# A change to a kernel

A Trainium2 kernel in raw Bass. Each change is traced through the code before it is run; then its result is given, and at the end why.

## The inputs

From the reference program:

~~~python
D_MODEL = 1024
BATCH = 1
SEQ = 256
DEPTH = 2
GRID_W = 64
CTX_LEN = 256
N_MOD = 6
NORM_EPS = 1e-6
NEG_INF = -1e30
ROPE_BASE = 10000.0
Q_BLOCK = 128
A_HEAD_DIM = 64
A_HEADS = D_MODEL // (2 * A_HEAD_DIM)
A_WIDTH = A_HEADS * A_HEAD_DIM
WIN_ROWS_MAX = 8
WIN_COLS = 16
B_WIDTH = D_MODEL // 2
B_CONV = 31
C_WIDTH = D_MODEL // 2
C_CONV = 3
D_QK_DIM = 64
D_V_DIM = 2 * D_QK_DIM
D_HEADS = D_MODEL // (4 * D_QK_DIM)
D_QK_COLS = D_HEADS * 2 * D_QK_DIM
D_WIDTH = D_HEADS * D_V_DIM
EVEN_IN = 3 * A_WIDTH + 2 * B_WIDTH
EVEN_OUT = A_WIDTH + B_WIDTH
ODD_IN = 3 * C_WIDTH + 2 * D_QK_COLS + D_WIDTH
ODD_OUT = C_WIDTH + D_WIDTH
N_GROUPS = 4
EXPERTS_PER_GROUP = 8
N_EXPERTS = N_GROUPS * EXPERTS_PER_GROUP
TOP_K = 2
D_EXPERT = D_MODEL // 4
N_EVEN = (DEPTH + 1) // 2
N_ODD = DEPTH // 2
kernel_name = "hybrid_natten_conformer_shortconv_diffattn_hmoe_dit"
_drawn_inputs = setup_inputs
def setup_inputs(seed: int = 0) -> dict:
    key = jax.random.key(seed)
    ks = iter(jax.random.split(key, 32))
    def nrm(shape, scale):
        return jax.random.normal(next(ks), shape, jnp.float32) * scale
    return {
        "x": nrm((BATCH, SEQ, D_MODEL), 1.0),
        "c": nrm((BATCH, D_MODEL), 1.0),
        "ctx": nrm((BATCH, CTX_LEN, D_MODEL), 1.0),
        "c_ctx": nrm((D_MODEL,), 1.0),
        "w_mod": nrm((DEPTH, D_MODEL, N_MOD * D_MODEL), D_MODEL ** -0.5),
        "b_mod": nrm((DEPTH, N_MOD * D_MODEL), 0.02),
        "norm_mix": 1.0 + nrm((DEPTH, D_MODEL), 0.05),
        "norm_ffn": 1.0 + nrm((DEPTH, D_MODEL), 0.05),
        "norm_final": 1.0 + nrm((D_MODEL,), 0.05),
        "even_w_in": nrm((N_EVEN, D_MODEL, EVEN_IN), D_MODEL ** -0.5),
        "even_w_out": nrm((N_EVEN, EVEN_OUT, D_MODEL), EVEN_OUT ** -0.5),
        "even_rpb": nrm((N_EVEN, A_HEADS, 2 * WIN_ROWS_MAX - 1, 2 * WIN_COLS - 1), 0.02),
        "even_dw": nrm((N_EVEN, B_CONV, B_WIDTH), B_CONV ** -0.5),
        "even_dw_b": nrm((N_EVEN, B_WIDTH), 0.01),
        "even_ln_g": 1.0 + nrm((N_EVEN, B_WIDTH), 0.05),
        "even_ln_b": nrm((N_EVEN, B_WIDTH), 0.01),
        "odd_w_in": nrm((N_ODD, D_MODEL, ODD_IN), D_MODEL ** -0.5),
        "odd_w_out": nrm((N_ODD, ODD_OUT, D_MODEL), ODD_OUT ** -0.5),
        "odd_conv": nrm((N_ODD, C_CONV, C_WIDTH), C_CONV ** -0.5),
        "odd_lambda": nrm((N_ODD, 4, D_QK_DIM), 0.1),
        "odd_subln": 1.0 + nrm((N_ODD, D_V_DIM), 0.05),
        "moe_wg": nrm((DEPTH, D_MODEL, N_GROUPS), D_MODEL ** -0.5),
        "moe_bg": nrm((DEPTH, N_GROUPS), 0.01),
        "moe_we": nrm((DEPTH, D_MODEL, N_EXPERTS), D_MODEL ** -0.5),
        "moe_be": nrm((DEPTH, N_EXPERTS), 0.01),
        "moe_w1": nrm((DEPTH, N_EXPERTS, D_MODEL, D_EXPERT), D_MODEL ** -0.5),
        "moe_w3": nrm((DEPTH, N_EXPERTS, D_MODEL, D_EXPERT), D_MODEL ** -0.5),
        "moe_w2": nrm((DEPTH, N_EXPERTS, D_EXPERT, D_MODEL), D_EXPERT ** -0.5),
    }
def setup_inputs(seed=0):
    import zlib
    import numpy as np
    out = dict(_drawn_inputs(seed))
    spreads = {}
    factors = {'even_rpb': 3.094, 'odd_subln': 2.754}
    for name, (base, spread) in spreads.items():
        noise = np.random.default_rng([zlib.crc32(name.encode()), seed]).standard_normal(out[name].shape)
        drawn = base * np.exp(spread * noise) if base else spread * noise
        out[name] = jnp.asarray(drawn.astype(out[name].dtype))
    for name, factor in factors.items():
        out[name] = (out[name] * factor).astype(out[name].dtype)
    return out
~~~

## The kernel

This version passes the check below. Parts that the changes do not touch are left out, as marked.

~~~python
from contextlib import ExitStack
import numpy as np
import concourse.bass as bass
from concourse import mybir
F32 = mybir.dt.float32
I32 = mybir.dt.int32
F16 = mybir.dt.float16
ALU = mybir.AluOpType
ACT = mybir.ActivationFunctionType
AX = mybir.AxisListType
P = 128
D = 1024
SEQ = 256
CTX = 256
TOK = SEQ + CTX
NCH = D // P
GRID_W = 64
WIN_COLS = 16
EPS = 1e-6
NEG = -1e30
A_HEADS = 8
A_DIM = 64
TAPS = 31
PAD = TAPS // 2
# ... lines 25 to 40 left out
LATENT, CONTEXT = 0, 1
# ... lines 42 to 70 left out
MOD_AFTER = {2 * m + 1: lv for m, lv in enumerate([(0, 5), (1, 0), (1, 1), (1, 3), (1, 4), (1, 5)])}
COL_AFTER = {2: (0, 3), 4: (0, 4)}
EVEN_BLOCKS = [("u", 0, 6), ("g", 0, 8), ("u", 1, 7), ("g", 1, 9), ("q", 0, 0), ("q", 1, 1),
               ("k", 0, 2), ("k", 1, 3), ("v", 0, 4), ("v", 1, 5)]
NORM_ORDER = [(1, 0, 3, 2), (3, 2, 1, 0), (1, 0, 3, 2), (1, 0), (1, 0)]
# ... lines 76 to 78 left out
def psum_plan():
    jobs = []
    def add(name, who, wide=1):
        jobs.append((name, who, wide))
    def transposed(k, *tiles):
        for t in tiles:
            for a in (0, 1):
                add(("hT", k, t, a), "act" if a else "dve")
# ... lines 87 to 93 left out
    def norm_and_logits(l, early):
# ... lines 95 to 99 left out
        add(("out", l, 0, 1), "dve")
        add(("lgT", l, 1), "act")
        for t in early + (1,):
            add(("lg", l, t), "dve")
        by_rows(l, *(early + (1,))[:1])
        transposed(k, 0)
# ... lines 106 to 117 stand in the diff
        for f in (0, 1):
            add((what, b, f), "act")
        if i in MOD_BEHIND:
            add(("mod",) + MOD_BEHIND[i], "dve")
    for n in range(UNITS):
        add(("PT", n), "act", 2)
# ... lines 124 to 129 left out
        if n in MOD_AFTER:
            add(("mod",) + MOD_AFTER[n], "dve")
        if n in COL_AFTER:
            add(("col",) + COL_AFTER[n], "dve")
    add(("OC", 3), "act")
    add(("mean",), "dve")
    add(("mod", 1, 2), "dve")
    add(("col", 1, 1), "dve")
    add(("col", 1, 0), "dve")
# ... lines 139 to 144 left out
    add(("slots", 0, 0), "dve")
    add(("slots", 0, 1), "dve")
    add(("col", 1, 4), "dve")
    add(("col", 1, 3), "dve")
    def stream(s):
# ... lines 150 to 152 left out
        for what, b, ft in CONV_WITH[k]:
            add((what, b, ft), "act" if what == "cc" else "dve")
    stream(LATENT)
    for what, s in (("dq", CONTEXT), ("dk", None)):
# ... lines 157 to 185 left out
    add(("slots", 1, 0), "dve")
    add(("slots", 1, 1), "dve")
    plan, drained, last_of_bank, at = {}, {"act": 0, "dve": 0}, {}, 0
    for n, (name, who, wide) in enumerate(jobs):
        at += at % wide
        banks = [(at + k) % BANKS for k in range(wide)]
        drained[who] += 1
        plan[name] = dict(n=n, bank=banks[0], wide=wide, full=n + 1, who=who, drained=drained[who],
                          before=[last_of_bank[b] for b in banks if b in last_of_bank])
        for b in banks:
            last_of_bank[b] = name
        at += wide
# ... lines 198 to 204 stand in the diff
    return at
EVEN_SLOTS = []
for i in range(len(EVEN_BLOCKS)):
    EVEN_SLOTS.append((("in0", i), 1))
    if i in MOD_BEHIND:
        EVEN_SLOTS.append((("mod",) + MOD_BEHIND[i], 4))
# ... lines 211 to 224 left out
def trunk(nc, A):
    plan = psum_plan()
    at = slots_before()
    ctx = ExitStack()
    with ctx:
# ... lines 230 to 234 left out
        ring = sb("ring", [P, RING, SLOT])
        RH = sb("RH", [P, 4096])
        RT = sb("RT", [P, 4096])
# ... lines 238 to 247 left out
        RM = sb("RM", [P, 2288])
        BIAS = sb("BIAS", [P, 4, 6, 64])
        PR = sb("PR", [P, 2, 512])
        chan = sb("chan", [P, 4, 40])
        cols = sb("cols", [P, 4, 2, 2, 4, 2])
        small = sb("small", [P, 256])
# ... lines 254 to 268 left out
        hT = RT[:, :].rearrange("p (c t) -> p c t", c=NCH)
# ... lines 270 to 272 left out
        PROBS = [PR[:, :, :], G[:, 0, :].rearrange("p (h k) -> p h k", h=2), G[:, 1, :].rearrange("p (h k) -> p h k", h=2)]
# ... lines 274 to 276 left out
        chan_rows = PR[:, 0, :]
        LAMROW = PR[:, 0, 0:256]
        V = RAB[:, 0:2048].rearrange("p (t d) -> p t d", t=4)
        Y = RAB[:, 2048:4096].rearrange("p (c t) -> p c t", c=4)
        DP = RAB[:, 2048:4096].rearrange("p (n k) -> p n k", n=4)
        Z = RM[:, :].rearrange("p (c s t) -> p c s t", c=4, s=2)
# ... lines 283 to 285 left out
        CU = RM[:, 0:4 * (SEQ + 2)].rearrange("p (c t) -> p c t", c=4)
        CC = RM[:, 1032:1032 + 1024].rearrange("p (c t) -> p c t", c=4)
        BIASF = BIAS[:, :, :, :].rearrange("p h j k -> p (h j k)")
        COS, SIN = BIASF[:, 0:SEQ], BIASF[:, SEQ:2 * SEQ]
# ... lines 290 to 306 left out
        sumsq = small[:, 0:20].rearrange("p (k t) -> p k t", k=5)
        root = small[:, 20:40].rearrange("p (k t) -> p k t", k=5)
        rstd = small[:, 40:60].rearrange("p (k t) -> p k t", k=5)
        eps = small[:, 60:61]
        nmax = small[:, 64:96]
        m1 = small[:, 96:97]
        m2 = small[:, 97:98]
        sums = small[:, 100:108]
        rsum = small[:, 112:116]
        lam = small[:, 116:124]
        subln = small[:, 124:125]
        sublns = small[:, 125:126]
        dss = small[:, 128:136]
# ... lines 320 to 325 stand in the diff
            names = "abcd"[:len(shape)]
            return RM[:, at:at + n].rearrange(f"p ({' '.join(names)}) -> p {' '.join(names)}",
                                              **{k: v for k, v in zip(names, shape)})
        logits = temp(0, 4, GROUPS + EXPERTS)
        chosen = RM[:, 144:208].bitcast(F16).rearrange("p (t e) -> p t e", t=4)
# ... lines 331 to 344 left out
        act_drained = sem("act_drained")
        dve_drained = sem("dve_drained")
        landed = [sem(f"landed{i}") for i in range(RING)]
        ring_free = sem("ring_free")
# ... lines 349 to 351 left out
        ld_const, ld_x, ld_ctx, ld_c, ld_bmod, ld_rows, ld_grow, ld_router, ld_lam, ld_rot, ld_final = (
            sem(n) for n in ("ld_const", "ld_x", "ld_ctx", "ld_c", "ld_bmod", "ld_rows", "ld_grow", "ld_router",
# ... lines 354 to 362 left out
        hT_latent, hT_context = sem("hT_latent"), sem("hT_context")
# ... lines 364 to 366 left out
        z_clear = sem("z_clear")
# ... lines 368 to 416 left out
        def hT_drained(eng, k):
            last = NORM_ORDER[k][-1]
            drained(eng, "hT", k, last, 0)
            drained(eng, "hT", k, last, 1)
# ... lines 421 to 424 left out
        def full(eng, *name):
            eng.wait_ge(psum_full, plan[name]["full"])
            return bank_of(name)
        def drained(eng, *name):
            job = plan[name]
            eng.wait_ge(act_drained if job["who"] == "act" else dve_drained, job["drained"])
# ... lines 431 to 443 left out
        def chained(eng, semaphore):
            count = [0]
            def step(ins, wait=True):
                count[0] += 1
                ins.then_inc(semaphore, 1)
# ... lines 449 to 454 left out
        def _(sp):
            sp.dma_start(const[:, :], A["consts"]).then_inc(ld_const, 16)
            slots_filled = [0]
            def load(halves):
# ... lines 459 to 461 left out
                for dst, src in halves(ring[:, n % RING, :]):
                    sp.dma_start(dst, src).then_inc(landed[n % RING], 16)
# ... lines 464 to 473 left out
            def modulation(l, vectors):
                for v in vectors:
                    w = A["w_mod"][l][:, D * v:D * (v + 1)]
                    for i in range(4):
                        def two_chunks(slot):
                            rows = w[512 * (i // 2):512 * (i // 2 + 1), :].rearrange("(p j) n -> p j n", j=4)
                            for r in (0, 1):
                                yield slot[:, D * r:D * (r + 1)], rows[:, 2 * (i % 2) + r, :]
                        load(two_chunks)
            def experts(l):
                base = at[f"moe{l}"]
                assert slots_filled[0] == base
                def weight(slot, landing, i, q, k):
# ... lines 487 to 489 left out
                    for a in (0, 1):
                        if k < 2:
                            src = w[:, 512 * a:512 * (a + 1), :].rearrange("e (p j) n -> p (e j n)", j=4)
                        else:
                            src = w.rearrange("e (p f) n -> p f (e n)", p=P)[:, a, :]
                        sp.dma_start(slot[:, 1024 * a:1024 * (a + 1)], src).then_inc(landing, 16)
# ... lines 496 to 528 left out
                    for q in range(PER_LOOP):
                        in_ring(i, q, 0)
                        in_ring(i, q, 1)
                        in_ring(i, q - 1, 2)
                in_ring(LAST_GROUP, PER_LOOP - 1, 2)
                slots_filled[0] += MOE_SLOTS
# ... lines 535 to 543 stand in the diff
                modulation(l, (v,))
            modulation(1, (2,))
            for b in range(4):
                columns(A["even_w_out"][0], b, rows="tiles")
            experts(0)
            for i, (_, _, b) in enumerate(ODD_BLOCKS):
                if i == 2:
                    sp.wait_ge(y_back[0], 16)
                columns(A["odd_w_in"][0], b, rows="tiles")
            for b in range(4):
                columns(A["odd_w_out"][0], b, rows="tiles")
# ... lines 555 to 557 left out
        def _(pe):
            order = iter(plan)
            used = [0]
            def open_bank(*name):
                assert next(order) == name, name
                for before in plan[name]["before"]:
                    drained(pe, *before)
                return bank_of(name)
            def close(mm):
                mm.then_inc(psum_full, 1)
            free_due = [0]
            def free(k):
                free_due[0] += k
            def freed(mm):
                if free_due[0]:
                    mm.then_inc(ring_free, free_due[0])
                    free_due[0] = 0
# ... lines 575 to 581 stand in the diff
                    if c % 2 == 0:
                        w = slot(first + c // 2).rearrange("p c n -> p (c n)").rearrange("p (r n) -> p r n", r=2)
                    for j in range(4):
                        mm = pe.matmul(bank[32 * j:32 * j + 32, 0:BLK], csilu[:, c, :], w[:, c % 2, BLK * j:BLK * (j + 1)],
                                       start=(c == 0), stop=(c == NCH - 1))
# ... lines 587 to 593 stand in the diff
                    pe.wait_ge(row_scale, 2 * l + (1 if v == 1 else 2))
                else:
                    drained(pe, "mod", l, v)
                pick = ident.rearrange("p (j k) -> p j k", j=4)[:, :, 0:2]
                for hf in (0, 1):
                    mm = pe.matmul(bank[:, 8 * hf:8 * hf + 8].rearrange("p (j s) -> p j s", j=4),
                                   modrow[:, v, P * hf:P * (hf + 1)], pick, start=True, stop=True)
                    freed(mm)
                close(mm)
            def transpose_tile(k, t):
                pe.wait_ge(x_normed, h_before[k] + NORM_ORDER[k].index(t) + 1)
                for a in (0, 1):
                    bank = open_bank("hT", k, t, a)
                    for j in range(4):
# ... lines 608 to 620 stand in the diff
                        freed(mm)
                return mm
            def by_token(bank, w, tiles, chunk_of):
                for i, t in enumerate(tiles):
                    for c in range(NCH):
                        mm = pe.matmul(bank[:, BLK * i:BLK * (i + 1)], chunk_of(c, t), w[:, c, :],
                                       start=(c == 0), stop=(c == NCH - 1))
                        if c == 0:
                            freed(mm)
                return mm
            def feature_logits(l, t):
                k = 1 + 2 * l
                for a in (0, 1):
                    drained(pe, "hT", k, t, a)
                pe.wait_ge(ld_router, 16 * 6 * (l + 1))
                bank = open_bank("lgT", l, t)
                for c in range(NCH):
                    p = 64 * (c % 2)
                    mm = pe.matmul(bank[p:p + 64, 0:P], WR[:, c, :], hT[:, c, P * t:P * (t + 1)],
                                   start=(c < 2), stop=(c >= NCH - 2))
                    freed(mm)
                close(mm)
            def token_logits(l, t):
                bank = open_bank("lg", l, t)
# ... lines 645 to 648 left out
                close(mm)
            def tile_rows(l, t):
                for a in (0, 1):
                    bank = open_bank("h2", l, t, a)
                    for j in range(4):
                        mm = pe.transpose(bank[:, P * j:P * (j + 1)], hT[:, 4 * a + j, P * t:P * (t + 1)], ident)
                        freed(mm)
                    close(mm)
# ... lines 657 to 710 left out
            def experts(l):
# ... lines 712 to 793 left out
                def used(i, q, ks):
                    first = isinstance(i, int) and i == 0
                    free(sum(not (first and (q, k) in HELD) for k in ks))
# ... lines 797 to 824 left out
                for q in range(PER_LOOP):
                    step(LAST_GROUP, q, c[q], ahead=(q < PER_LOOP - 1))
                Hd(LAST_GROUP, PER_LOOP - 1)
                Dn(LAST_GROUP, PER_LOOP - 1)
                used(LAST_GROUP, PER_LOOP - 1, (2,))
# ... lines 830 to 845 stand in the diff
                drained(pe, "q", ft // 2, ft % 2)
                drained(pe, "k", ft // 2, ft % 2)
                k0 = 0 if qt < 2 else SEQ
                for hh in (0, 1):
                    p = slice(A_DIM * hh, A_DIM * (hh + 1))
                    mm = pe.matmul(bank[:, hh, k0:TOK], QK[p, ft, P * qt:P * (qt + 1)], QK[p, 4 + ft, k0:TOK],
# ... lines 852 to 857 stand in the diff
                w = slot(at["in0", i])
                if what == "v":
                    for tp in (0, 1):
                        bank = open_bank(what, b, tp)
                        close(by_token(bank, w, (2 * tp, 2 * tp + 1), lambda c, t: hT[:, c, P * t:P * (t + 1)]))
# ... lines 863 to 869 stand in the diff
            def probs_T(n):
                bank = open_bank("PT", n)
                pe.wait_ge(probs_ready, n + 1)
                for hh in (0, 1):
                    for kt in range(0 if n % 4 < 2 else 2, 4):
                        mm = pe.transpose(bank[:, hh, P * kt:P * (kt + 1)], PROBS[n % 3][:, hh, P * kt:P * (kt + 1)], ident)
                        freed(mm)
                close(mm)
            def weighted(what, hp):
                bank = open_bank(what, hp)
# ... lines 880 to 886 left out
                for i, kt in enumerate(tiles):
                    for hh in (0, 1):
                        p, h = slice(A_DIM * hh, A_DIM * (hh + 1)), 2 * hp + hh
                        mm = pe.matmul(bank[p, 0:SEQ], V[:, kt, A_DIM * h:A_DIM * (h + 1)], probs[:, hh, i, :],
                                       start=(i == 0), stop=(kt == 3))
                close(mm)
            mods = iter(range(len(MOD_AFTER)))
            for n in range(UNITS):
# ... lines 895 to 901 left out
                if n in MOD_AFTER:
                    modulation(*MOD_AFTER[n], at["mod"] + 4 * next(mods))
# ... lines 904 to 907 left out
            pe.wait_ge(conv_step, 4 * TAPS)
# ... lines 909 to 944 left out
            def stream_T(s):
                banks = [open_bank("xT", s, i) for i in range(4)]
                for t in (2 * s + 1, 2 * s):
                    pe.wait_ge(x_normed, h_before[2] + NORM_ORDER[2].index(t) + 1)
# ... lines 949 to 980 left out
            def projected(what, b):
                w = slot(in1[what, b])
                tok = SEQ if what == "dq" else TOK
                for ft in (0, 1):
                    bank = open_bank(what, b, ft)
                    first = b == 0 and ft == 0
                    close(by_feature(bank[:, 0:tok], w, ft, hT[:, :, 0:tok],
                                     stream=(LATENT if what == "dq" else CONTEXT) if first else None))
# ... lines 989 to 1034 left out
            w = [slot(at["out1"] + b) for b in range(4)]
# ... lines 1036 to 1039 left out
            for g in (0, 1):
                bank = open_bank("DT", g)
# ... lines 1042 to 1044 left out
                close(mm)
            drained(pe, "DT", 1)
            def mixed_half(t, h):
                open_bank("out", 1, t, h)
                close(out_of(banks[t, h], dT, range(4, NCH), w, t, h))
                if t == 0:
                    free(2)
# ... lines 1052 to 1059 left out
        def _(act):
            step = chained(act, act_step)
            def drain(out, bank, func=ACT.Copy, **kw):
                act.activation(out, bank, func, **kw).then_inc(act_drained, 1)
            for s, name in ((LATENT, "c"), (CONTEXT, "c_ctx")):
                src = A[name][0] if name == "c" else A[name]
# ... lines 1066 to 1076 stand in the diff
                    act.dma_start(modrow[s:P:32, v, :], bias[v]).then_inc(ld_bias1[v], 16)
                    if v in (1, 4):
                        name = "norm_mix" if v == 1 else "norm_ffn"
                        act.dma_start(grow[s:P:32, v // 4, :],
                                      A[name][1].rearrange("(j n) -> j n", n=BLK)).then_inc(ld_bias1[v], 16)
            def store_gate(l, v):
                drained(act, "mod", l, v)
                for s in (LATENT, CONTEXT)[:2 - l]:
                    act.dma_start(gate_row[l, v][s, :].rearrange("(j n) -> j n", n=BLK),
                                  modrow[s:P:32, v, :]).then_inc(gate_stored[l, v], 16)
            def router_weights(l):
                for a in (0, 1):
                    half = slice(512 * a, 512 * (a + 1))
                    act.dma_start(WR[:, 4 * a:4 * a + 4, 0:GROUPS],
                                  A["moe_wg"][l, half, :].rearrange("(c p) n -> p c n", p=P)).then_inc(ld_router, 16)
                    act.dma_start(WR[:, 4 * a:4 * a + 4, GROUPS:GROUPS + EXPERTS],
                                  A["moe_we"][l, half, :].rearrange("(c p) n -> p c n", p=P)).then_inc(ld_router, 16)
                act.dma_start(RB[:, 0:GROUPS], A["moe_bg"][l:l + 1, :].broadcast_to([P, GROUPS])).then_inc(ld_router, 16)
                act.dma_start(RB[:, GROUPS:], A["moe_be"][l:l + 1, :].broadcast_to([P, EXPERTS])).then_inc(ld_router, 16)
            def position_bias(h):
                rpb = A["even_rpb"]
                rows, cols = rpb.shape[2:]
                for half, row in ((0, 5), (1, 4)):
                    src = bass.AP(rpb.tensor, (h * rows + row) * cols + WIN_COLS - GRID_W,
                                  [[1, GRID_W], [cols, 6], [1, GRID_W]])
                    act.dma_start(BIAS[64 * half:64 * half + 64, h % 4, :, :], src).then_inc(ld_bias[h % 4], 16)
            act.wait_ge(zeroed, 1)
            for s in (LATENT, CONTEXT):
                act.dma_start(modrow[s:P:32, :, :],
                              A["b_mod"][0].rearrange("(v j n) -> j v n", j=4, n=BLK)).then_inc(ld_bmod, 16)
                for k, name in enumerate(("norm_mix", "norm_ffn")):
                    act.dma_start(grow[s:P:32, k, :], A[name][0].rearrange("(j n) -> j n", n=BLK)).then_inc(ld_bmod, 16)
# ... lines 1109 to 1116 left out
            def norm_tile(k, i):
# ... lines 1118 to 1125 left out
                act.activation(root[:, k, t:t + 1], sumsq[:, k, t:t + 1], ACT.Sqrt,
                               scale=1.0 / D, bias=eps).then_inc(norm_root, 1)
            def squares_of(l, t, h):
# ... lines 1129 to 1135 left out
                else:
                    act.activation(root[:, 1 + 2 * l, t:t + 1], part[:, 1:2], ACT.Sqrt,
                                   scale=1.0 / D, bias=part[:, 2:3]).then_inc(norm_root, 1)
# ... lines 1139 to 1147 left out
            def combine_pair(l, first):
                tiles = TILE_ORDER[tiles_of[l]][first:first + 2]
                for t in tiles:
                    act.wait_ge(y_back[t], 16 * (l + 1))
                    act.activation(back[t][:, 0:D], back[t][:, 0:D], ACT.Identity,
                                   scale=topw[:, t, 0:1]).then_inc(y_scaled, 1)
                for i in (first, first + 1):
                    norm_tile(2 * l + 2, i)
            def stream_T(s):
                for i in (1, 3):
                    bank = full(act, "xT", s, i)
                    for r in (0, 1):
                        ins = act.activation(hT[:, 2 * i + r, SEQ * s:SEQ * (s + 1)], bank[:, SEQ * r:SEQ * (r + 1)], ACT.Identity,
                                             scale=cols[:, 2, 1, r, i, s:s + 1], bias=cols[:, 2, 0, r, i, s:s + 1])
                    ins.then_inc(act_drained, 1)
            def rows_reversed(x):
                return x.rearrange("p (r t) -> p r t", t=GRID_W)[:, :, ::-1]
            def transposed(k):
                for t in NORM_ORDER[k]:
                    bank = full(act, "hT", k, t, 1)
                    drain(hT[:, 4:8, P * t:P * (t + 1)], bank.rearrange("p (j t) -> p j t", j=4))
            def modulated(l, t):
                k, s = 1 + 2 * l, t // 2
                bank = full(act, "hT", k, t, 1)
                drained(act, "col", l, 3)
                drained(act, "col", l, 4)
                for j in range(4):
                    c = 4 + j
                    ins = act.activation(hT[:, c, P * t:P * (t + 1)], bank[:, P * j:P * (j + 1)], ACT.Identity,
                                         scale=cols[:, k, 1, c % 2, c // 2, s:s + 1], bias=cols[:, k, 0, c % 2, c // 2, s:s + 1])
                ins.then_inc(act_drained, 1)
# ... lines 1179 to 1203 left out
            def experts(l):
# ... lines 1205 to 1247 left out
                    for q in range(PER_LOOP):
                        one(i, q, c[q])
                c = extra_counts(act, l, LAST_GROUP)
                for q in range(PER_LOOP):
                    one(LAST_GROUP, q, c[q], ahead=(q < PER_LOOP - 1))
# ... lines 1253 to 1270 stand in the diff
                keys = slice(0 if n % 4 < 2 else SEQ, TOK)
                for hh in (0, 1):
                    ins = act.activation(PROBS[n % 3][:, hh, keys], bank[:, hh, keys], ACT.Exp, bias=nmax[:, 2 * n + hh:2 * n + hh + 1],
                                         accum_out=sums[:, 2 * (n % 4) + hh:2 * (n % 4) + hh + 1])
                ins.then_inc(act_drained, 1)
# ... lines 1276 to 1282 stand in the diff
                        exps(n)
                for f in (0, 1):
                    if what == "u":
                        bank = full(act, what, b, f)
                        drain(Z[:, 2 * b + f, :, PAD:PAD + SEQ], bank.rearrange("p (s t) -> p s t", s=2))
# ... lines 1288 to 1293 left out
                    elif what == "q":
                        bank = full(act, what, b, f)
                        act.activation(rows_reversed(QK[:, 2 * b + f, 0:SEQ]), bank[:, 0:SEQ].rearrange("p (r t) -> p r t", t=GRID_W),
                                       ACT.Copy, scale=A_DIM ** -0.5)
                        drain(QK[:, 2 * b + f, SEQ:TOK], bank[:, SEQ:TOK], scale=A_DIM ** -0.5)
# ... lines 1299 to 1303 left out
            def head_outputs(what, hp):
                bank = full(act, what, hp)[:, 0:SEQ]
                if what == "OL":
                    drain(rows_reversed(aT[:, hp, 0:SEQ]), bank.rearrange("p (r t) -> p r t", t=GRID_W))
                else:
                    drain(aT[:, hp, SEQ:TOK], bank)
# ... lines 1310 to 1312 left out
            act.wait_ge(conv_step, 4 * TAPS)
            for n in range(UNITS):
# ... lines 1315 to 1322 left out
                else:
                    drain(PTC[:, :, :, P * (qt - 2):P * (qt - 1)], bank[:, :, SEQ:TOK].rearrange("p h (k q) -> p h k q", k=2))
# ... lines 1325 to 1330 left out
                if n == 3:
                    drained(act, "col", 0, 3)
                    bias_row(3)
                    store_gate(0, 5)
                if n == 5:
                    drained(act, "col", 0, 4)
# ... lines 1337 to 1348 left out
            drain(SD, full(act, "var"), ACT.Sqrt, scale=1.0 / 512, bias=eps)
            for ct in range(4):
                act.wait_ge(ln_scaled, ct + 1)
                act.activation(Y[:, ct, :], Y[:, ct, :], ACT.Silu, scale=chan[:, ct, 32:33],
                               bias=chan[:, ct, 33:34]).then_inc(b_ready, 1)
# ... lines 1354 to 1363 left out
            act.dma_start(BIASF[:, 0:512], A["rotary"]).then_inc(ld_rot, 16)
            act.dma_start(LAMROW, A["odd_lambda"].rearrange("o a b -> o (a b)").broadcast_to([P, 256])).then_inc(ld_lam, 16)
# ... lines 1366 to 1374 left out
            def diff_exps(n):
                act.wait_ge(max_ready, UNITS + n + 1)
                for m in (0, 1):
                    drain(DP[:, 2 * (n % 2) + m, :], ps[:, plan["DS", n, m]["bank"], :], ACT.Exp,
                          bias=nmax[:, 2 * n + m:2 * n + m + 1], accum_out=sums[:, 2 * (n % 4) + m:2 * (n % 4) + m + 1])
            def conv_halves(n):
                for what, b, ft in CONV_WITH[n]:
                    if what == "cc":
                        drain(CC[:, 2 * b + ft, :], full(act, what, b, ft)[:, 0:SEQ])
            for b in (0, 1):
                for f in (0, 1):
                    drain(DQ[:, 2 * b + f, :], full(act, "dq", b, f)[:, 0:SEQ], scale=64 ** -0.5)
# ... lines 1387 to 1409 left out
            act.activation(droot, dss, ACT.Sqrt, scale=1.0 / P, bias=eps).then_inc(o_root, 1)
            for g in (0, 1):
                drain(dT[:, 2 * g:2 * g + 2, :], full(act, "DT", g).rearrange("p (h q) -> p h q", h=2), ACT.Identity, scale=sublns)
# ... lines 1413 to 1417 left out
            act.dma_start(GF, A["norm_final"].rearrange("(o d) -> o d", o=1).broadcast_to([P, D])).then_inc(ld_final, 16)
# ... lines 1419 to 1421 left out
            for i, t in enumerate(TILE_ORDER[2]):
                act.wait_ge(final_ready, i + 1)
                act.dma_start(A["out"][0, P * t:P * (t + 1), :], H[:, t, :]).then_inc(stored, 16)
        @block.vector
        def _(dve):
            step = chained(dve, dve_step)
            def done(ins):
                ins.then_inc(dve_drained, 1)
            step(dve.memset(eps, EPS))
            dve.memset(csilu[:, :, :], 0.0).then_inc(dve_zeroed, 1)
# ... lines 1432 to 1439 stand in the diff
                    dve.wait_ge(ld_bmod, 96)
                else:
                    dve.wait_ge(ld_bias1[v], 64 if v in (1, 4) else 32)
                done(dve.tensor_tensor(modrow[:, v, :], bank[:, 0:BLK], modrow[:, v, :], ALU.add))
                if v in (1, 4):
                    drained(dve, "mod", l, v)
                    dve.scalar_tensor_tensor(out=modrow[:, v, :], in0=modrow[:, v, :], scalar=1.0,
                                             in1=grow[:, v // 4, :], op0=ALU.add, op1=ALU.mult).then_inc(row_scale, 1)
            def normed_tile(k, t):
                dve.wait_ge(norm_root, h_before[k] + NORM_ORDER[k].index(t) + 1)
                step(dve.reciprocal(rstd[:, k, t:t + 1], root[:, k, t:t + 1]))
                dve.tensor_scalar(H[:, t, :], X[:, t, :], rstd[:, k, t:t + 1], None, ALU.mult).then_inc(x_normed, 1)
            def final_tile(t):
                dve.wait_ge(norm_root, h_before[4] + NORM_ORDER[4].index(t) + 1)
# ... lines 1454 to 1457 left out
            def transposed(k):
                for t in NORM_ORDER[k]:
                    bank = full(dve, "hT", k, t, 0)
                    done(dve.tensor_copy(hT[:, 0:4, P * t:P * (t + 1)], bank.rearrange("p (j t) -> p j t", j=4)))
            def modulated(l, t):
                k, s = 1 + 2 * l, t // 2
                bank = full(dve, "hT", k, t, 0)
                drained(dve, "col", l, 3)
                drained(dve, "col", l, 4)
                for c in range(4):
                    ins = dve.tensor_scalar(hT[:, c, P * t:P * (t + 1)], bank[:, P * c:P * (c + 1)],
                                            cols[:, k, 1, c % 2, c // 2, s:s + 1], cols[:, k, 0, c % 2, c // 2, s:s + 1],
                                            ALU.mult, ALU.add)
                done(ins)
            def gated_half(l, t, h):
                i = 2 * NORM_ORDER[1 + 2 * l].index(t) + h
# ... lines 1474 to 1502 left out
            def route(l):
# ... lines 1504 to 1579 left out
                drained(dve, "slots", l, 1)
# ... lines 1581 to 1622 left out
            def combine_pair(l, first):
                for i in (first, first + 1):
# ... lines 1625 to 1634 left out
            def stream_T(s):
                for i in (0, 2):
                    bank = full(dve, "xT", s, i)
                    for r in (0, 1):
                        ins = dve.tensor_scalar(hT[:, 2 * i + r, SEQ * s:SEQ * (s + 1)], bank[:, SEQ * r:SEQ * (r + 1)],
                                                cols[:, 2, 1, r, i, s:s + 1], cols[:, 2, 0, r, i, s:s + 1], ALU.mult, ALU.add)
                    done(ins)
            def columns_of(l, v):
                done(dve.tensor_copy(cols[:, 2 * l + v // 3, v % 3, :, :, :].rearrange("p h j s -> p (h j s)"),
                                     full(dve, "col", l, v)[:, 0:16]))
            for t in NORM_ORDER[0]:
                normed_tile(0, t)
# ... lines 1647 to 1660 stand in the diff
                if k == 0:
# ... lines 1662 to 1667 stand in the diff
                    for i in (0, 1):
                        if k:
                            dve.wait_ge(conv_step, 2 * (TAPS * pair + k - 1) + i + 1)
                        tap(2 * pair + i, k).then_inc(conv_step, 1)
                modulation(0, 2 + pair)
            def maxima(n):
# ... lines 1674 to 1677 left out
                if qt < 2:
                    dve.wait_ge(bias_ready, 2 * ft + 2)
                    start, slot = (2 - 2 * qt) * GRID_W, 2 * (ft % 2)
                    bias = BIAS[:, slot:slot + 2, :, :].rearrange("p h j k -> p h (j k)")[:, :, start:start + SEQ]
                    step(dve.tensor_tensor(bank[:, :, 0:SEQ], bank[:, :, 0:SEQ], bias, ALU.add))
                step(dve.tensor_reduce(small[:, 96:98], bank[:, :, 0 if qt < 2 else SEQ:TOK], AX.X, ALU.max))
                dve.tensor_scalar(nmax[:, 2 * n:2 * n + 2], small[:, 96:98], -1.0, None, ALU.mult).then_inc(max_ready, 1)
            def normalise(n):
                drained(dve, "S", n)
                probs = PROBS[n % 3][:, :, 0 if n % 4 < 2 else SEQ:TOK]
# ... lines 1688 to 1694 left out
            modulation(0, 4)
# ... lines 1696 to 1706 left out
            for ct in range(4):
                ins = dve.scalar_tensor_tensor(out=Y[:, ct, :], in0=bank, scalar=-1.0 / 512, in1=Y[:, ct, :],
                                               op0=ALU.mult, op1=ALU.add)
                ins.then_inc(centred, 1)
# ... lines 1711 to 1754 left out
            def diff_maxima(n):
# ... lines 1756 to 1759 left out
                dve.tensor_scalar(nmax[:, 2 * n:2 * n + 2], small[:, 96:98], -1.0, None, ALU.mult).then_inc(max_ready, 1)
                dve.wait_ge(max_ready, UNITS + n + 1)
            def diff_normalise(n):
# ... lines 1763 to 1765 left out
                k, first, second = 2 * (n % 4), DP[:, 2 * (n % 2), :], DP[:, 2 * (n % 2) + 1, :]
# ... lines 1767 to 1834 left out
        def _(pool):
# ... lines 1836 to 1839 left out
            pool.memset(RM[:, :], 0.0).then_inc(z_clear, 1)
            def mask(h):
                pool.wait_ge(ld_bias[h % 4], 32 * (h // 4 + 1))
                for half in (0, 1):
# ... lines 1844 to 1847 left out
                    ins = pool.affine_select(out=hi, in_=hi, compare_op=ALU.is_ge, fill=NEG, base=54,
# ... lines 1849 to 1851 left out
                    else:
                        ins.then_inc(bias_ready, 1)
# ... lines 1854 to 1856 left out
            def experts(l):
                n0 = EXPERTS * l
                pool.wait_ge(h_stored, 16 * (4 if l == 0 else 6))
                drained(pool, "slots", l, 0)
                def gather(i, q):
# ... lines 1862 to 1865 left out
                    col = idx[:, 0, 0, e:e + 1] if isinstance(e, int) else idx[:, 0, 0, bass.ds(e, 1)]
                    pool.tensor_copy(GIDX[q % 4], col).then_inc(gidx_ready, 1)
# ... lines 1868 to 1872 left out
                def scatter(i, q):
# ... lines 1874 to 1876 left out
                    col = idx[:, 0, 1, e:e + 1] if isinstance(e, int) else idx[:, 0, 1, bass.ds(e, 1)]
                    pool.tensor_copy(SIDX[b], col).then_inc(sidx_ready, 1)
# ... lines 1879 to 1976 left out
~~~

## The check

Each version is built for the chip and then run in the instruction-level simulator with its race detector on. The run must end, and the outputs must be finite and agree with the reference within bounds. A version can fail by a data race, a semaphore race, a deadlock, NaN or inf, wrong values, a read of memory that it has not written, or a refusal by the build. The simulator fills memory that was never written with NaN and refuses most reads of bytes that still belong to an earlier tile. The race detector takes semaphore waits and drains, with what follows from them, as order. Queue order serves between TensorE's matmuls and transposes, except in the row-tile case below; on another engine it does not order a compute instruction's write after an earlier compute instruction's read, whatever the distance. It also counts as data races, when nothing orders them, two engines on one PSUM bank and 32-partition quadrant, reads included; two matmuls from different row tiles of one tiling mode into one bank and quadrant; and two Pool instructions in which different Q7 cores both read or both write the same 16 partitions, the cores being counted from each operand's start partition. A wait on an engine's compute instruction covers its earlier compute instructions. Most reads of SBUF or PSUM bytes last written under another tensor's name are refused, padding included.

## Change 1, to the kernel above

~~~diff
--- before.py
+++ after.py
@@ -106,12 +106,18 @@
         add(("lgT", l, 0), "act")
         add(("lg", l, 0), "dve")
         by_rows(l, *(early + (1,))[1:], 0)
-    add(("chan",), "dve")
     transposed(0, *NORM_ORDER[0])
     for v in (1, 0):
         add(("mod", 0, v), "dve")
         add(("col", 0, v), "dve")
+        if v == 1:
+            for f in (0, 1):
+                add(("u", 0, f), "act")
+    add(("shift",), "dve")
+    add(("chan",), "dve")
     for i, (what, b, _) in enumerate(EVEN_BLOCKS):
+        if i == 0:
+            continue
         if (what, b) == ("v", 0):
             for n in range(S_AHEAD):
                 add(("S", n), "act", 2)
@@ -198,7 +204,7 @@
     return plan
 def slots_before():
     at, n = {}, 0
-    for name, slots in (("mod0a", 8), *EVEN_SLOTS, ("mod", 24), ("mod12", 4), ("out0", 4),
+    for name, slots in (("mod01", 4), EVEN_SLOTS[0], ("mod00", 4), *EVEN_SLOTS[1:], ("mod", 24), ("mod12", 4), ("out0", 4),
                         ("moe0", MOE_SLOTS), ("in1", 12), ("out1", 4), ("moe1", MOE_SLOTS)):
         at[name] = n
         n += slots
@@ -320,6 +326,7 @@
         droot = small[:, 136:144]
         drstd = small[:, 144:152]
         topw = small[:, 152:160].rearrange("p (t k) -> p t k", t=4)
+        first_shift = small[:, 208:212]
         sumsq_parts = small[:, 176:208].rearrange("p (l t b) -> p l t b", l=2, t=4)
         def temp(at, *shape):
             n = int(np.prod(shape))
@@ -535,9 +542,11 @@
                 load_gate(sp, l, 5)
             sp.dma_start(X[:, 0:2, :], A["x"][0].rearrange("(t p) d -> p t d", p=P)).then_inc(ld_x, 16)
             sp.dma_start(X[:, 2:4, :], A["ctx"][0].rearrange("(t p) d -> p t d", p=P)).then_inc(ld_ctx, 16)
-            modulation(0, (1, 0))
+            modulation(0, (1,))
             for i, (_, _, b) in enumerate(EVEN_BLOCKS):
                 columns(A["even_w_in"][0], b, rows="tiles")
+                if i == 0:
+                    modulation(0, (0,))
                 if i in MOD_BEHIND:
                     modulation(MOD_BEHIND[i][0], MOD_BEHIND[i][1:])
             for l, v in MOD_AFTER.values():
@@ -575,7 +584,7 @@
             def slot(n):
                 pe.wait_ge(landed[n % RING], 32 * (n // RING + 1))
                 return ring[:, n % RING, :].rearrange("p (c n) -> p c n", n=BLK)
-            def modulation(l, v, first):
+            def modulation(l, v, first, give=4):
                 bank = open_bank("mod", l, v)
                 pe.wait_ge(c_silu, 1)
                 for c in range(NCH):
@@ -587,7 +596,7 @@
                         if c == 0 and j == 0:
                             freed(mm)
                 close(mm)
-                free(4)
+                free(give)
             def columns_of(l, v):
                 bank = open_bank("col", l, v)
                 if v in (1, 4):
@@ -608,13 +617,13 @@
                         mm = pe.transpose(bank[:, P * j:P * (j + 1)], H[:, t, 512 * a + P * j:512 * a + P * (j + 1)], ident)
                         freed(mm)
                     close(mm)
-            def by_feature(bank, w, ft, moving, modulated=False, stream=None):
+            def by_feature(bank, w, ft, moving, modulated=None, stream=None):
                 for c in range(NCH):
                     if stream is not None and c % 2 == 0:
                         drained(pe, "xT", stream, c // 2)
-                    if modulated:
-                        pe.wait_ge(hT_latent, c + 1)
-                        pe.wait_ge(hT_context, c + 1)
+                    if modulated is not None:
+                        pe.wait_ge(hT_latent, NCH * modulated + c + 1)
+                        pe.wait_ge(hT_context, NCH * modulated + c + 1)
                     mm = pe.matmul(bank, w[:, c, P * ft:P * (ft + 1)], moving[:, c, :],
                                    start=(c == 0), stop=(c == NCH - 1))
                     if c == 0:
@@ -830,16 +839,31 @@
                 pe.wait_ge(y_ready, n0 + EXPERTS)
                 pe.wait_ge(x_y_ready, pe.snap(extras))
             pe.wait_ge(ld_const, 16)
+            for t in NORM_ORDER[0]:
+                transpose_tile(0, t)
+            modulation(0, 1, at["mod01"])
+            columns_of(0, 1)
+            first_w = slot(at["in0", 0])
+            for ft in (0, 1):
+                bank = open_bank("u", 0, ft)
+                close(by_feature(bank, first_w, ft, hT, modulated=0 if ft == 0 else None))
+            modulation(0, 0, at["mod00"], give=0)
+            columns_of(0, 0)
+            bank = open_bank("shift")
+            drained(pe, "col", 0, 0)
+            for ft in (0, 1):
+                for c in range(NCH):
+                    mm = pe.matmul(bank[:, 2 * ft:2 * ft + 2], first_w[:, c, P * ft:P * (ft + 1)],
+                                   cols[:, 0, 0, c % 2, c // 2, :], start=(c == 0), stop=(c == NCH - 1))
+                    freed(mm)
+            close(mm)
+            free(1 + 4)
             bank = open_bank("chan")
             pe.wait_ge(ld_rows, 16 * 5)
             for c in range(4):
                 mm = pe.transpose(bank[:, 40 * c:40 * c + 37], chan_rows[0:37, P * c:P * (c + 1)], ident[0:37, 0:37])
+                freed(mm)
             close(mm)
-            for t in NORM_ORDER[0]:
-                transpose_tile(0, t)
-            for i, v in enumerate((1, 0)):
-                modulation(0, v, at["mod0a"] + 4 * i)
-                columns_of(0, v)
             def scores(n):
                 ft, qt = n // 4, n % 4
                 bank = open_bank("S", n)
@@ -852,6 +876,8 @@
                                    start=True, stop=True)
                 close(mm)
             for i, (what, b, _) in enumerate(EVEN_BLOCKS):
+                if i == 0:
+                    continue
                 if (what, b) == ("v", 0):
                     for n in range(S_AHEAD):
                         scores(n)
@@ -863,7 +889,7 @@
                 else:
                     for ft in (0, 1):
                         bank = open_bank(what, b, ft)
-                        close(by_feature(bank, w, ft, hT, modulated=(i == 0 and ft == 0)))
+                        close(by_feature(bank, w, ft, hT, modulated=1 if i == 1 and ft == 0 else None))
                 free(1)
                 if i in MOD_BEHIND:
                     modulation(*MOD_BEHIND[i], at[("mod",) + MOD_BEHIND[i]])
@@ -1066,11 +1092,6 @@
                 for a in (0, 1):
                     act.dma_start(craw[:, s, 4 * a:4 * a + 4],
                                   src[512 * a:512 * (a + 1)].rearrange("(p j) -> p j", j=4)).then_inc(ld_c, 16)
-            at_row = 0
-            for name, n in (("even_dw", TAPS), ("even_dw_b", 1), ("even_ln_g", 1), ("even_ln_b", 1), ("odd_conv", 3)):
-                src = A[name][0] if n > 1 else A[name]
-                act.dma_start(chan_rows[at_row:at_row + n, :], src).then_inc(ld_rows, 16)
-                at_row += n
             def bias_row(v):
                 bias = A["b_mod"][1].rearrange("(v j n) -> v j n", j=4, n=BLK)
                 for s in (LATENT, CONTEXT):
@@ -1253,18 +1274,35 @@
                 copy_y(LAST_GROUP, PER_LOOP - 1)
             norm(0)
             transposed(0)
-            drained(act, "col", 0, 0)
+            drained(act, "col", 0, 1)
             hT_drained(act, 0)
             for c in range(NCH):
-                j, hf = c // 2, c % 2
                 act.activation(hT[:, c, SEQ:TOK], hT[:, c, SEQ:TOK], ACT.Identity,
-                               scale=cols[:, 0, 1, hf, j, CONTEXT:CONTEXT + 1],
-                               bias=cols[:, 0, 0, hf, j, CONTEXT:CONTEXT + 1]).then_inc(hT_context, 1)
+                               scale=cols[:, 0, 1, c % 2, c // 2, CONTEXT:CONTEXT + 1]).then_inc(hT_context, 1)
+            at_row = 0
+            for name, n in (("even_dw", TAPS), ("even_dw_b", 1), ("even_ln_g", 1), ("even_ln_b", 1), ("odd_conv", 3)):
+                src = A[name][0] if n > 1 else A[name]
+                act.dma_start(chan_rows[at_row:at_row + n, :], src).then_inc(ld_rows, 16)
+                at_row += n
+            for f in (0, 1):
+                full(act, "u", 0, f)
+            drained(act, "col", 0, 0)
+            act.wait_ge(hT_context, NCH)
+            for c in range(NCH):
+                act.activation(hT[:, c, SEQ:TOK], hT[:, c, SEQ:TOK], ACT.Identity,
+                               bias=cols[:, 0, 0, c % 2, c // 2, CONTEXT:CONTEXT + 1]).then_inc(hT_context, 1)
+            act.wait_ge(z_clear, 1)
+            drained(act, "shift")
+            for f in (0, 1):
+                bank = full(act, "u", 0, f)
+                for s in (LATENT, CONTEXT):
+                    ins = act.activation(Z[:, f, s, PAD:PAD + SEQ], bank[:, SEQ * s:SEQ * (s + 1)], ACT.Identity,
+                                         bias=first_shift[:, 2 * f + s:2 * f + s + 1])
+                ins.then_inc(act_drained, 1)
             for h in range(4):
                 position_bias(h)
             router_weights(0)
             act.dma_start(subln, A["odd_subln"].rearrange("o p -> p o")).then_inc(ld_lam, 16)
-            act.wait_ge(z_clear, 1)
             def exps(n):
                 act.wait_ge(max_ready, n + 1)
                 bank = bank_of(("S", n))
@@ -1276,7 +1314,7 @@
                 if n % 4 == 1 and n // 4 < 2:
                     for hh in (0, 1):
                         position_bias(2 * (n // 4) + 4 + hh)
-            for what, b, _ in EVEN_BLOCKS:
+            for what, b, _ in EVEN_BLOCKS[1:]:
                 if (what, b) == ("v", 0):
                     act.wait_ge(gated_in, 4)
                     for n in range(S_AHEAD):
@@ -1432,8 +1470,6 @@
             dve.wait_ge(ld_const, 16)
             step(dve.tensor_copy(zero_one[:, 0, :], const[:, C_TRI:C_TRI + P]), wait=False)
             step(dve.tensor_copy(zero_one[:, 1, :], ones))
-            bank = full(dve, "chan")[:, 0:160].rearrange("p (c k) -> p c k", c=4)
-            done(dve.tensor_copy(chan[:, :, 0:37], bank[:, :, 0:37]))
             def modulation(l, v):
                 bank = full(dve, "mod", l, v)
                 if l == 0:
@@ -1647,14 +1683,23 @@
             transposed(0)
             modulation(0, 1)
             columns_of(0, 1)
+            hT_drained(dve, 0)
+            drained(dve, "col", 0, 1)
+            for c in range(NCH):
+                dve.tensor_scalar(hT[:, c, 0:SEQ], hT[:, c, 0:SEQ], cols[:, 0, 1, c % 2, c // 2, LATENT:LATENT + 1],
+                                  None, ALU.mult).then_inc(hT_latent, 1)
             modulation(0, 0)
             columns_of(0, 0)
-            hT_drained(dve, 0)
+            for f in (0, 1):
+                full(dve, "u", 0, f)
             drained(dve, "col", 0, 0)
+            dve.wait_ge(hT_latent, NCH)
             for c in range(NCH):
-                j, hf = c // 2, c % 2
-                dve.tensor_scalar(hT[:, c, 0:SEQ], hT[:, c, 0:SEQ], cols[:, 0, 1, hf, j, LATENT:LATENT + 1],
-                                  cols[:, 0, 0, hf, j, LATENT:LATENT + 1], ALU.mult, ALU.add).then_inc(hT_latent, 1)
+                dve.tensor_scalar(hT[:, c, 0:SEQ], hT[:, c, 0:SEQ], cols[:, 0, 0, c % 2, c // 2, LATENT:LATENT + 1],
+                                  None, ALU.add).then_inc(hT_latent, 1)
+            done(dve.tensor_copy(first_shift, full(dve, "shift")[:, 0:4]))
+            bank = full(dve, "chan")[:, 0:160].rearrange("p (c k) -> p c k", c=4)
+            done(dve.tensor_copy(chan[:, :, 0:37], bank[:, :, 0:37]))
             def tap(ct, k):
                 out = Y[:, ct, :].rearrange("p (s t) -> p s t", s=2)
                 z = Z[:, ct, :, k:k + SEQ]
@@ -1662,6 +1707,7 @@
                     return dve.tensor_scalar(out, z, chan[:, ct, 0:1], chan[:, ct, TAPS:TAPS + 1], ALU.mult, ALU.add)
                 return dve.scalar_tensor_tensor(out=out, in0=z, scalar=chan[:, ct, k:k + 1], in1=out,
                                                 op0=ALU.mult, op1=ALU.add)
+            drained(dve, "chan")
             for pair in (0, 1):
                 dve.wait_ge(gated_in, 2 * pair + 2)
                 for k in range(TAPS):
~~~

### Trace

1. The hunks, in order.
 - `psum_plan`: job `chan` moves behind the first two modulations. `("u",0,0/1)` move between `col 0 1` and `mod 0 0`. Job `("shift",)` is new, and block 0 is skipped in the loop.
 - `slots_before`: `mod0a` (8) becomes `mod01` (4), `in0,0` (1), `mod00` (4).
 - `first_shift = small[:, 208:212]`.
 - SP: loads are reordered to mod(0,1), block 0, mod(0,0).
 - PE `modulation` gains `give`; `by_feature` gains a numeric `modulated`.
 - PE prologue: u block 0, mod/col (0,0), shift matmuls, then chan.
 - PE loop: block 0 is skipped, and block 1 waits for the second round of hT.
 - ACT: the `chan_rows` DMAs move later; hT context is scaled, then shifted; Z gets u plus `first_shift`; the loop uses `EVEN_BLOCKS[1:]`.
 - DVE: the same split for the latent half, copies of shift and chan, and `drained(dve, "chan")` before the taps.

2. Does the plan order match the PE order? Plan: eight hT, `mod 0 1`, `col 0 1`, `u 0 0`, `u 0 1`, `mod 0 0`, `col 0 0`, `shift`, `chan`, then `g 0`. PE: four `transpose_tile`, `modulation(0,1)`, `columns_of(0,1)`, two u banks, `modulation(0,0)`, `columns_of(0,0)`, shift, chan, then i=1. These are equal, so `assert next(order) == name` holds.

3. Do the drain counts match each engine? ACT drains hT (4), then u 0 0 and u 0 1, which is its order in the plan. DVE drains hT (4), mod 01, col 01, mod 00, col 00, shift, chan. The code runs `modulation(0,1)`, `columns_of(0,1)`, `modulation(0,0)`, `columns_of(0,0)`, `done(... first_shift ...)`, `done(... chan ...)`. Both agree, so every `drained` names the instruction meant.

4. PSUM banks, taking the eight of the chip: hT 0-7, mod01 0, col01 1, u 2 and 3, mod00 4, col00 5, shift 6, chan 7, g0 0 and 1, u1 2 and 3. u1 waits for the drains of u0, which ACT makes after `drained(act, "shift")`; PE has issued shift and chan by then. There is no cycle here.
 Does one more job upset later wide pairs? `at += at % wide` rounds at the first S. The later plan therefore moves by 0 or 2 banks, an even amount, and the spacing behind that point is unchanged. `BANKS` and the bank choice inside `experts` are left out; the printed lines take banks from `plan`.

5. Ring slots: mod01 is 0-3, in0,0 is 4, mod00 is 5-8, in0,1 is 9. SP loads 4, then 1, then 4 slots, the same order. The sum of 9 equals the former 8+1, so later slots keep their numbers. `landed` expects 32 per use, from two DMAs each.
 Frees: `free(4)` goes out on the first matmul of `columns_of(0,1)`. `modulation(0,0, give=0)` frees nothing. `free(1 + 4)` goes out on the first chan transpose, making 9. Slot 4 is read by shift until then. Could slot 4 be refilled early? Its refill must follow the fifth free, and the count stands at 4 until chan. Loads through number 8 must land with 4 freed, which takes RING of at least 5; its value is left out. In chan the free is put on c=0 and `close` on c=3, so no instruction carries both. The Trainium skill's tensor engine page says matmuls complete in program order, so the chan transpose signals after the shift reads.

6. hT, first round. DVE waits `hT_drained(dve, 0)` (both engines' drains of tile 2, the last) and `drained(dve,"col",0,1)`, then scales chunks 0..7, raising `hT_latent` to 8. ACT does the same for context with `drained(act,"col",0,1)`. PE for ft=0 waits `NCH*0+c+1`: 1 at c=0, 5 at c=4, 8 at c=7. ft=1 has no waits but follows the same queue's waits.

7. hT, second round. Can the in-place add overtake PE's reads? DVE runs `full(dve,"u",0,f)` for f=0,1; the second wait covers every u matmul, and ACT does the same. The engine's own earlier write is covered by `wait_ge(hT_latent, NCH)` and `wait_ge(hT_context, NCH)`. The col 00 values are covered by `drained(..., "col", 0, 0)`. PE at i=1, ft=0 waits 9..16, and each count reaches 16. The v blocks read after that. Writing `cols[:,0,0]` touches other bytes than the `cols[:,0,1]` being read.

8. Is there a wait cycle? PE u needs both first rounds, and these need col 01, which precedes u on PE. mod 00 and col 00 on DVE come after its scaling. The second rounds need u and col 00. Shift needs col 00 only. Chan needs `ld_rows` 80, whose five DMAs ACT issues straight after its first round, before its wait for u. The DVE copy of shift follows its adds, which wait only on u and col 00. ACT waits for shift's drain and `z_clear`, and Pool's clear waits for none of these. Every edge points backwards.

9. Values. Block 0 gives (h·scale)W in u and shift·W in the new bank; their sum is (h·scale+shift)W. Columns are indexed `c % 2, c // 2`, and `modrow` is taken with hf and 32j, so channel 256j+128hf is chunk 2j+hf, as the weight rows are. The shift bank holds ft=0 at columns 0:2 and ft=1 at 2:4, with s inside; ACT reads `2*f+s`. Chunk output m lands on partition m, the same as u's. Accumulation: ft=0 has finished when the `start` of ft=1 clears the bits; the PSUM page says only bits are cleared, not data, so columns 0:2 stay.

10. Operands. The moving operand `cols[:, 0, 0, c%2, c//2, :]` is [128,2] fp32, output [128,2] in one bank. ACT reads PSUM with a pointer bias in SBUF, and DVE copies 4 columns PSUM to SBUF. All are legal. `first_shift` at 208:212 follows `sumsq_parts`, which ends at 208, inside `small` of 256; any user of `small` in left-out lines is unseen. It is written by DVE and read after `drained(act,"shift")`.

11. Z for block 0: ACT waits `z_clear`, then writes four [128,256] runs at PAD. Each second instruction increments `act_drained`, covering the first of its pair. The former drain signalled once per f too, so the gate's view of Z is unchanged.

12. `chan_rows` is PR[:,0,:]. Its DMAs are now later; is PR overwritten meanwhile? `exps` writes PROBS only after `max_ready`, from DVE maxima after S, which PE issues behind chan and its `ld_rows` wait. Any early scratch use of PR lies in left-out lines. The taps read `chan` after the new `drained(dve, "chan")`; ACT's chan columns 32 and 33 are read far later, behind `ln_scaled`.

13. Weighing: no printed line gives a fault. The riskiest access is the in-place second write of hT while block 0 may be reading it, closed by `full(dve, "u", 0, f)` and its ACT twin; next is `first_w` held over modulation (0,0), closed by `give=0` with `free(1 + 4)`. What remains is unseen: RING, the experts' banks, other uses of `small` and PR. The forecast is a pass.

Verdict before the run: it passes the check (chance of passing: 84 in 100).

### Result

The version passed the check. It also gave the right result on a Trainium2 chip.

## Why change 1 passed

A near version failed with a data race:

~~~text
RaceCondition: Single-core race (core 0)
READ(ring) without proper synchronization with prior op WRITE(ring) that updates landed4 to 48, but this READ only waited on landed4 >= 32. The prior op is SDMA packets on HWDGE queue of SP (qSPDynamicHW) engines 0,1,2,3,4,5,6,7,8,9,10,11,12,13,14,15 (#35 on engine 0).
Prior Instruction I-92 :  SP DMACopy wait:S[ring_free]>=5 out=[dt.float32@ring_set+8192:[[24576, 128], [1, 1024]]] in=[dt.float32@in_w_mod_set+3160064:[[24576, 128], [1, 1024]]] queue=qSPDynamicHW mode=Copy oob_is_err=True cce_op=AluOpType.bypass single_packet=False ant_dge_precooked=True  update:S[landed4]+=16
[cut]
~~~

From that version to this one:

~~~diff
--- before.py
+++ after.py
@@ -585,5 +585,5 @@
                 pe.wait_ge(landed[n % RING], 32 * (n // RING + 1))
                 return ring[:, n % RING, :].rearrange("p (c n) -> p c n", n=BLK)
-            def modulation(l, v, first):
+            def modulation(l, v, first, give=4):
                 bank = open_bank("mod", l, v)
                 pe.wait_ge(c_silu, 1)
@@ -597,5 +597,5 @@
                             freed(mm)
                 close(mm)
-                free(4)
+                free(give)
             def columns_of(l, v):
                 bank = open_bank("col", l, v)
@@ -848,5 +848,5 @@
                 bank = open_bank("u", 0, ft)
                 close(by_feature(bank, first_w, ft, hT, modulated=0 if ft == 0 else None))
-            modulation(0, 0, at["mod00"])
+            modulation(0, 0, at["mod00"], give=0)
             columns_of(0, 0)
             bank = open_bank("shift")
@@ -858,5 +858,5 @@
                     freed(mm)
             close(mm)
-            free(1)
+            free(1 + 4)
             bank = open_bank("chan")
             pe.wait_ge(ld_rows, 16 * 5)
@@ -1708,4 +1708,5 @@
                 return dve.scalar_tensor_tensor(out=out, in0=z, scalar=chan[:, ct, k:k + 1], in1=out,
                                                 op0=ALU.mult, op1=ALU.add)
+            drained(dve, "chan")
             for pair in (0, 1):
                 dve.wait_ge(gated_in, 2 * pair + 2)
~~~

The easiest place to break is the weight slot of block 0. It is now read twice: by the u matmuls, and again as `first_w` by the shift matmuls, with `modulation(0, 0, ...)` between them.

The message gives the ring. The row step 24576 is 12 slots of 2048, so offset 8192 is slot 4, which holds `at["in0", 0]`. Its refill is load 16, and SP issues it after `ring_free >= 5`.

In the near version `modulation(0, 0, at["mod00"])` called `free(4)`. The first matmul of `columns_of(0, 0)` then raised `ring_free` from 4 to 8 before the shift reads. I-92, a `w_mod` load, could therefore overwrite slot 4 and take `landed4` from 32 to 48, while the reader had waited only for 32. The reader is likely a shift matmul, since the message does not name it.

Here `give=0` keeps the count at 4, and `free(1 + 4)` puts all five on the first chan transpose, behind every shift matmul. The Trainium skill's tensor engine page says matmuls complete in program order, so that increment follows the reads. The deciding rule, that a refill must be ordered after the last read of its slot, comes from the message.

The in-place adds on hT are likewise held behind `full(dve, "u", 0, f)` and its ACT twin.

The trace in hindsight. The forecast was right. Step 5 decided it: the count stays at 4 until chan and then becomes 9. Step 7 closed the hT rewrite.

Step 8 has two false words. The adds "wait only on u and col 00", but `dve.wait_ge(hT_latent, NCH)` is a third wait. "Shift needs col 00 only", but `open_bank` also waits for the hT drain of bank 6. Neither makes a cycle.

The message settles RING as 12, above the 5 that step 5 required. It also places modulation (0,2) in loads 13 to 16, so no modulation lies between g0 and u1, as step 4's banks assumed.

Step 8's claim about Pool's clear, step 11's on the gate and parts of steps 10 and 12 rested on left-out lines. The pass shows no fault there in the simulator.

To carry over. When a change reads a ring slot a second time after other work on the same queue, count every free issued before that last read, including frees for other slots, because a counting semaphore releases slots in load order.
